# A change to a kernel

A Trainium2 kernel in Tile. Each change is traced through the code before it is run; then its result is given, and at the end why.

## The inputs

From the reference program:

~~~python
D_MODEL = 1024
BATCH = 1
SEQ = 256
DEPTH = 1
ATT_Q_HEADS = 8
ATT_KV_HEADS = 2
ATT_HEAD_DIM = 64
WINDOW = 128
ATT_BLOCK = 128
GLA_HEADS = 4
GLA_DK = 64
GLA_DV = 128
GLA_GATE_RANK = 16
GLA_GATE_NORMALIZER = 16.0
GLA_CHUNK = 64
N_EXPERTS = 32
TOP_K = 4
D_EXPERT = 1024
SWIGLU_LIMIT = 7.0
SWIGLU_ALPHA = 1.702
MOE_BLOCK = 128
NORM_EPS = 1e-6
ATT_WIDTH = ATT_Q_HEADS * ATT_HEAD_DIM
ATT_KV_WIDTH = ATT_KV_HEADS * ATT_HEAD_DIM
GLA_K_WIDTH = GLA_HEADS * GLA_DK
GLA_V_WIDTH = GLA_HEADS * GLA_DV
MIX_WIDTH = ATT_WIDTH + GLA_V_WIDTH
IN_SPLITS = (ATT_WIDTH, ATT_KV_WIDTH, ATT_KV_WIDTH, GLA_K_WIDTH, GLA_K_WIDTH, GLA_V_WIDTH, GLA_V_WIDTH, GLA_GATE_RANK)
IN_WIDTH = 2 * ATT_WIDTH + 2 * ATT_KV_WIDTH + 2 * GLA_K_WIDTH + 2 * GLA_V_WIDTH + GLA_GATE_RANK - ATT_WIDTH
D_FF = 2816
A_HEADS = 8
A_HEAD_DIM = 64
A_WIDTH = A_HEADS * A_HEAD_DIM
MOBA_BLOCK = 256
MOBA_TOPK = 3
Q_CHUNK = 64
G_GROUPS = 8
G_CHUNK = 128
G_WIDTH = 512
G_GROUP_DIM = G_WIDTH // G_GROUPS
def setup_inputs(seed=0):
    out = dict(first_inputs(seed))
    for name, value in second_inputs(seed + 1).items():
        if name != "x":
            out[name + "_2"] = value
    return out
def setup_inputs(seed=0):
    import zlib
    import numpy as np
    out = dict(_drawn_inputs(seed))
    spreads = {}
    factors = {'g_post_mix': 4.626,
     'g_post_ffn': 8.0,
     'g_gla_norm': 2.715,
     'sinks': 4.359,
     'b_router': 3.606,
     'b_mlp1': 7.807,
     'b_mlp2': 8.0,
     'ffn1_norm_2': 2.792,
     'mix_norm_2': 2.812,
     'gmlp_ln_g_2': 8.0,
     'gmlp_ln_b_2': 45.82,
     'gmlp_b_s_2': 3.798,
     'b_gate_2': 8.0,
     'ffn2_norm_2': 3.149}
    for name, (base, spread) in spreads.items():
        noise = np.random.default_rng([zlib.crc32(name.encode()), seed]).standard_normal(out[name].shape)
        drawn = base * np.exp(spread * noise) if base else spread * noise
        out[name] = __import__('jax').numpy.asarray(drawn.astype(out[name].dtype))
    for name, factor in factors.items():
        out[name] = (out[name] * factor).astype(out[name].dtype)
    return out
~~~

## The kernel

This version passes the check below. Parts that the changes do not touch are left out, as marked.

~~~python
from contextlib import ExitStack
import numpy as np
import concourse.bass as bass
import concourse.tile as tile
from concourse import mybir
from concourse.bass import ds
from concourse._compat import with_exitstack
F32 = mybir.dt.float32
F32R = mybir.dt.float32r
BF16 = mybir.dt.bfloat16
I32 = mybir.dt.int32
U32 = mybir.dt.uint32
AF = mybir.ActivationFunctionType
OP = mybir.AluOpType
AX = mybir.AxisListType
ET = mybir.EngineType
T = 256
D = 1024
KD = D // 128
NE = 32
CAP = 64
FF = 2816
NF = FF // 128
EPS = 1e-6
NEG = -3.0e38
# ... lines 26 to 33 stand in the diff
    nc = tc.nc
    dbg = dbg or {}
    def dump(name, ap):
        if name in dbg:
            nc.gpsimd.dma_start(dbg[name], ap)
    const = ctx.enter_context(tc.tile_pool(name="const", bufs=1))
    xpool = ctx.enter_context(tc.tile_pool(name="xres", bufs=2))
    ring = ctx.enter_context(tc.tile_pool(name="ring", bufs=1))
    rst = ctx.enter_context(ExitStack())
    mconst = rst.enter_context(tc.tile_pool(name="mconst", bufs=1))
    b13 = mconst.tile([128, 2 * D], BF16, name="b13")
    oh3 = mconst.tile([128, NE], BF16, name="oh3")
    b2 = mconst.tile([32, D], F32, name="b2")
    psA = ctx.enter_context(tc.tile_pool(name="psA", bufs=4, space=bass.MemoryType.PSUM))
    psW = ctx.enter_context(tc.tile_pool(name="psW", bufs=4, space=bass.MemoryType.PSUM))
    ctx.enter_context(tc.manual_schedule())
    def acc(name):
        return psA.tile([128, 512], F32, name=name, tag="acc")
    def wps(name):
        return psW.tile([128, 512], F32, name=name, tag="w")
    chunks = []
    state = {"loaded": 0}
    slots = [(ring, "chunk", NA, 10 ** 9)] * NA
    slot_of = {}
    tiles = {}
    where = {}
    def add(key, *parts):
        where[key] = len(chunks)
        chunks.append(parts)
    def load_more():
        while state["loaded"] < len(chunks) and slots:
            i = state["loaded"]
            s = slots.pop(0)
            if i >= s[3]:
# ... lines 68 to 71 left out
            for view, src in chunks[i]:
                nc.sync.dma_start(view(t), src)
            state["loaded"] += 1
    def raw(key):
        return tiles[where[key]]
    def done(key):
        slots.append(slot_of[where[key]])
        load_more()
# ... lines 80 to 103 left out
    for e in range(n_experts):
        for k in range(KD):
            add(("m1", e, k), (flat(2048), I["w_mlp1"][0, e, k * 128:(k + 1) * 128, :]))
        for k in range(4):
            add(("m2", e, k), (cols(2, 1024), I["w_mlp2"][0, e, k * 256:(k + 1) * 256, :]
# ... lines 109 to 128 left out
    x_tok = xpool.tile([128, 2, D], F32, name="x_tok", tag="x")
# ... lines 130 to 135 left out
    for name, n in names:
        row[name] = r
        src = I[name] if len(I[name].shape) == 1 else I[name][0]
        nc.scalar.dma_start(vecs[r:r + n, :], src.rearrange("(c p) -> c p", p=128))
# ... lines 140 to 144 left out
    def bcast(name, n, src):
        t = const.tile([128, n], F32, name=name)
        nc.scalar.dma_start(t, bass.AP(tensor=src.tensor, offset=src.offset, ap=[[0, 128], [1, n]]))
# ... lines 148 to 159 left out
    ident = const.tile([128, 128], F32, name="ident")
# ... lines 161 to 166 left out
    nc.vector.memset(avg, 1.0 / D)
    pat = [[1, 128]]
    nc.gpsimd.affine_select(ident, ones, pat, OP.is_equal, 0.0, base=0, channel_multiplier=-1)
    nc.gpsimd.affine_select(upper, ones, pat, OP.is_ge, 0.0, base=0, channel_multiplier=-1)
    nc.gpsimd.affine_select(strict, ones, pat, OP.is_gt, 0.0, base=0, channel_multiplier=-1)
# ... lines 172 to 176 left out
    for q in range(4):
        nc.vector.tensor_copy(fold[32 * q:32 * q + 32, :], ident[0:32, 0:32])
# ... lines 179 to 198 left out
    slot1 = iota("slot1", CAP, 1)
# ... lines 200 to 202 left out
    def transpose(dst, src):
        nc.tensor.transpose(dst, src, ident)
    def split(pool, src, shape, name, tag, bufs, hi_view=None):
        hi = pool.tile(shape, F32R, name=name + "h", tag=tag + "h", bufs=bufs)
        lo = pool.tile(shape, F32R, name=name + "l", tag=tag + "l", bufs=bufs)
        nc.scalar.activation(hi, src, AF.Copy)
        nc.vector.tensor_tensor(lo, src, hi.bitcast(F32), op=OP.subtract)
        return hi, lo
    def mm3(ps, wl, xl, nk, first=True, k0=0):
        (wh, wo), (xh, xo) = wl, xl
        for k in range(nk):
            for a, b in ((wh(k), xh[:, k0 + k, :]), (wh(k), xo[:, k0 + k, :]), (wo(k), xh[:, k0 + k, :])):
                nc.tensor.matmul(ps, a, b, start=first, stop=False, skip_group_check=True)
# ... lines 216 to 227 left out
    class Rstd:
# ... lines 229 to 231 left out
        def add(self, c, square):
            if self.p is None:
                self.p = self.ps("st")
            g = c % 4
            nc.tensor.matmul(self.p[32 * g:32 * g + 32, :T], avg[:, 0:32], square, start=(c < 4), stop=(c >= 4),
                             tile_position=(0, 32 * g), skip_group_check=True)
        def tokens(self):
# ... lines 239 to 242 left out
            for b in range(2):
                nc.tensor.matmul(q[:, b:b + 1], part[:, b * 128:(b + 1) * 128], over32[:, 0:1], start=(b == 0),
                                 stop=(b == 1), skip_group_check=True)
# ... lines 246 to 249 left out
        def rows(self):
            u = self.ps("st3")
            for b in range(2):
                nc.tensor.matmul(u[:, b * 128:(b + 1) * 128], self.y[:, b:b + 1].to_broadcast([128, 128]), ident,
                                 start=(b == 0), stop=(b == 1), skip_group_check=True)
            return u[:, :T]
    def gain_split(pool, x, gain):
        hi = pool.tile([128, KD, T], F32R, name="nhi", tag="nhi", bufs=1)
        lo = pool.tile([128, KD, T], F32R, name="nlo", tag="nlo", bufs=1)
        for c in range(KD):
            nc.scalar.activation(hi[:, c, :], x[:, c, :], AF.Copy, scale=gain(c))
# ... lines 261 to 263 left out
    def rstd_of(pool, x):
# ... lines 265 to 272 left out
        nc.vector.tensor_copy(rs, st.rows())
        return rs
    def down3(banks, w, xh, xl, first):
        wh, wl = w
        for c in range(KD):
# ... lines 278 to 280 left out
            for a, b in ((wh[:, cs], xh), (wh[:, cs], xl), (wl[:, cs], xh)):
                nc.tensor.matmul(o, a, b, start=f, stop=False, skip_group_check=True)
# ... lines 283 to 286 left out
    class Attention:
# ... lines 288 to 291 left out
        def scores(self, i):
            pool, qT, kT, mask = self.pool, self.qT, self.kT(i), self.mask
            ps = [wps("sc0"), wps("sc1")]
            for s in range(2):
                r = slice(64 * s, 64 * s + 64)
                nc.tensor.matmul(ps[s][:, 128:384], qT[r, i, 128:256], kT[r, :], start=True, stop=False,
                                 skip_group_check=True)
                nc.tensor.matmul(ps[s][:, 0:128], qT[r, i, 0:128], kT[r, 0:128], start=False, stop=True,
                                 skip_group_check=True)
# ... lines 301 to 307 left out
            if self.sink is not None:
                sb = self.sink[:, None, 2 * i:2 * i + 2].to_broadcast([128, 2, 2])
# ... lines 310 to 313 left out
            for h in range(2):
                for b, sl in ((0, slice(0, 128)), (1, slice(128, 384))):
                    nc.scalar.activation(S[:, h, sl], S[:, h, sl], AF.Exp, bias=nm[:, b, h:h + 1],
                                         accum_out=l[:, b, h:h + 1])
            if self.sink is not None:
                nc.vector.tensor_tensor(l, l, es, op=OP.add)
            nc.vector.reciprocal(rl, l)
            for b, sl in ((0, slice(0, 128)), (1, slice(128, 384))):
                n = sl.stop - sl.start
                nc.vector.tensor_tensor(S[:, :, sl], S[:, :, sl], rl[:, b, :][:, :, None].to_broadcast([128, 2, n]),
                                        op=OP.mult)
        def values(self, i):
            S = self.S.pop(i)
            PT = self.pool.tile([128, 2, 3, 128], F32, name="PT", tag="PT", bufs=1)
            for h in range(2):
# ... lines 329 to 331 left out
                nc.scalar.activation(PT[:, h], pt[:, :384].rearrange("p (s q) -> p s q", s=3), AF.Copy)
            po = wps("pvo")
            for b in range(2):
                for s in range(2):
# ... lines 336 to 338 left out
                    if b == 0:
                        nc.tensor.matmul(o[:, 0:256], v, PT[:, s, 0:2, :], start=True, stop=False, skip_group_check=True)
                    else:
                        nc.tensor.matmul(o[:, 128:256], v, PT[:, s, 2, :], start=False, stop=True,
                                         skip_group_check=True)
            nc.scalar.activation(self.hi[:, i, :], po[:, :T], AF.Copy)
            nc.vector.tensor_tensor(self.lo[:, i, :], po[:, :T], self.hi[:, i, :].bitcast(F32), op=OP.subtract)
    class Units:
        def __init__(self, pool, bufs, ahead):
            self.pool, self.bufs, self.ahead = pool, bufs, ahead
            self.items, self.got, self.next = [], {}, 0
        def plan(self, key, view, last, spec=None):
            self.items.append((key, view, last, spec))
        def emit_to(self, n):
            while self.next < min(n, len(self.items)):
                key, view, last, spec = self.items[self.next]
                src = view(raw(key))
                hi = self.pool.tile([128, 1024], F32R, name="uh", tag="uh", bufs=self.bufs)
                lo = self.pool.tile([128, 1024], F32R, name="ul", tag="ul", bufs=self.bufs)
                vh, vl = (hi, lo) if spec is None else (spec(hi), spec(lo))
                nc.scalar.activation(vh, src, AF.Copy)
                nc.vector.tensor_tensor(vl, src, vh.bitcast(F32), op=OP.subtract)
                self.got[self.next] = (hi, lo)
                self.next += 1
                if last:
                    done(key)
        def get(self, i):
            self.emit_to(i + 1 + self.ahead)
# ... lines 367 to 372 left out
    modT = const.tile([128, 48], F32, name="modT")
# ... lines 374 to 379 left out
    def twice(j):
        return lambda t: t.rearrange("p (k n) -> p k n", n=256)[:, :, j * 64:(j + 1) * 64][:, :, None, :] \
            .to_broadcast([128, KD, 2, 64])
# ... lines 383 to 386 left out
    with ExitStack() as ph:
        P = ph.enter_context(tc.tile_pool(name="pre", bufs=1, side="right"))
# ... lines 389 to 401 left out
        nc.tensor.transpose(p[:, 128:160], cvec, ident[0:32, 0:32])
# ... lines 403 to 419 left out
        def modulate(i, ks):
            if 0 in ks:
                modp[i] = acc("modp")
            p = modp[i]
            for k in ks:
                w = raw(("ada", i, k))
# ... lines 426 to 428 left out
                done(("ada", i, k))
        def modulated(i):
# ... lines 431 to 436 left out
            nc.vector.tensor_tensor(modT[:, 16 * i:16 * i + 16].rearrange("p (g b) -> p b g", g=4),
# ... lines 438 to 446 left out
        rs = st.rows()
        xn = sq
        for c in range(0, KD, 2):
            nc.vector.tensor_tensor(xn[:, c:c + 2, :], xT[:, c:c + 2, :], rs[:, None, :].to_broadcast([128, 2, T]),
# ... lines 451 to 453 left out
        dump("mod0", modT[:, 0:16])
        nc.vector.scalar_tensor_tensor(gs[:, 0, :], modT[:, 8:16], 1.0, vT[:, 0:8], op0=OP.add, op1=OP.mult)
        ts = {}
        for c in range(KD + 1):
            if c < KD:
                t = ts[c] = E.tile([128, T], F32, name="nt", tag="nt", bufs=3)
                nc.vector.tensor_scalar(t, xn[:, c, :], gs[:, 0, c:c + 1], modT[:, c:c + 1], op0=OP.mult, op1=OP.add)
                nc.scalar.activation(h1h[:, c, :], t, AF.Copy)
# ... lines 462 to 464 left out
        Z = S0.enter_context(tc.tile_pool(name="att", bufs=1, side="right"))
# ... lines 466 to 485 left out
        def to_tok(src, dst):
            pt = wps("tt")
            for b in range(2):
                transpose(pt[:, b * 128:(b + 1) * 128], src[:, b * 128:(b + 1) * 128])
            nc.vector.tensor_copy(dst, pt[:, :256].rearrange("p (b c) -> p b c", b=2))
        def logit_shift():
            p = wps("lb")
            for k in range(KD):
                nc.tensor.matmul(p[:, 0:NE], modT[:, 24 + k:25 + k].to_broadcast([128, 128]), w_rt[:, k, :],
                                 start=(k == 0), stop=(k == KD - 1))
            nc.vector.tensor_tensor(lbias, p[:, 0:NE], rout_b, op=OP.add)
        def first_biases():
            for n in range(0, 2 * D, 512):
# ... lines 499 to 509 left out
        nc.scalar.dma_start(b2, I["b_mlp2"][0])
        nc.gpsimd.memset(oh3[96:128, :], 0.0)
        nc.gpsimd.memset(b13[96:128, :], 0.0)
        for q in range(3):
            nc.gpsimd.tensor_copy(oh3[32 * q:32 * q + 32, :], ident[0:32, 0:32])
        bT = Z.tile([128, 8, 64], F32, name="bT")
        gl = Z.tile([128, 512], F32, name="gl")
        qs, ks, kd, qe = (Z.tile([128, 2, T], F32, name=n) for n in ("qs", "ks", "kd", "qe"))
# ... lines 518 to 526 left out
        def gla_gate():
# ... lines 528 to 533 left out
            for b in range(2):
                nc.tensor.matmul(pz[:, b * 256:(b + 1) * 256], gaT[:, b * 128:(b + 1) * 128], w_up,
                                 start=(b == 0), stop=False, skip_group_check=True)
# ... lines 537 to 539 left out
            nc.scalar.activation(ge, ge, AF.Ln, bias=1.0)
            nc.vector.scalar_tensor_tensor(gl, pz, 0.0, ge, op0=OP.min, op1=OP.subtract)
            nc.vector.tensor_scalar(gl, gl, 1.0 / 16.0, None, op0=OP.mult)
        def gla_sums():
            pb = wps("bp")
            for j in range(2):
                for b in range(2):
                    nc.tensor.matmul(pb[:, j * 256 + b * 128:j * 256 + (b + 1) * 128],
                                     gl[:, b * 256 + j * 128:b * 256 + (j + 1) * 128], ublk,
                                     start=(j == 0 and b == 0), stop=False, skip_group_check=True)
# ... lines 550 to 552 left out
        def gla_scale():
            def g64(t):
                return t.rearrange("p j (n t) -> p (j n) t", t=64)
            mid = bT[:, :, 31:32].to_broadcast([128, 8, 64])
            last = bT[:, :, 63:64].to_broadcast([128, 8, 64])
            for dst, src, a, b in ((qs, gqT, bT, mid), (ks, gkT, mid, bT), (kd, gkT, last, bT), (qe, gqT, bT, None)):
                t = Z.tile([128, 8, 64], F32, name="gexp", tag="gexp", bufs=2)
                if b is None:
# ... lines 561 to 564 left out
                nc.vector.tensor_tensor(g64(dst), g64(src), t, op=OP.mult)
        def gla_scores():
            for h in range(4):
                pa = wps("pa")
                r = slice(64 * (h % 2), 64 * (h % 2) + 64)
                for b in range(2):
                    t = slice(b * 128, (b + 1) * 128)
                    nc.tensor.matmul(pa[:, b * 128:(b + 1) * 128], ks[r, h // 2, t], qs[r, h // 2, t],
                                     start=(b == 0), stop=False, skip_group_check=True)
                nc.vector.copy_predicated(AT[:, h, :, :], ublk_i[:, None, :].to_broadcast([128, 2, 128]),
# ... lines 575 to 580 left out
        def gla_states():
            for n in range(3):
                pkv = wps("pkv")
                r = slice(64 * (n % 2), 64 * (n % 2) + 64)
                for j in range(2):
                    nc.tensor.matmul(pkv[:, j * 256:(j + 1) * 256], kdt[r, n // 2, j, :],
                                     gv[r, n // 2, j * 256:(j + 1) * 256], start=(j == 0), stop=False,
                                     skip_group_check=True)
# ... lines 589 to 598 left out
        def gla_out(b):
            po = wps("po")
            for h in range(4):
                nc.tensor.matmul(po[:, h * 128:(h + 1) * 128], AT[:, h, b, :], gv[:, b, h * 128:(h + 1) * 128],
                                 start=(h == 0), stop=False, skip_group_check=True)
            for j in range(2):
                for c in range(2):
# ... lines 606 to 608 left out
                    nc.tensor.matmul(po[64 * c:64 * c + 64, j * 256:(j + 1) * 256], qe[:, j, n * 64:(n + 1) * 64],
                                     sts[:, n - 1, j, :], start=False, stop=False, skip_group_check=True)
            nc.scalar.activation(o_sb[:, b], po.rearrange("p (h v) -> p h v", h=4), AF.Copy)
# ... lines 612 to 621 left out
        def gla_end(h):
# ... lines 623 to 625 left out
            of = Z.tile([128, T], F32, name="of", tag="of", bufs=2)
            nc.vector.scalar_tensor_tensor(of, pt[:, :T], 0.5, sgT[:, h, :], op0=OP.mult, op1=OP.mult)
            nc.scalar.activation(mixh[:, 4 + h, :], of, AF.Copy)
# ... lines 629 to 634 left out
        def m(i, *ks):
            return lambda: modulate(i, ks)
        after = {
            6: pieces(gla_gate, lambda: A.scores(0), m(1, 0, 1)),
            7: pieces(gla_sums, lambda: A.scores(1)),
            8: pieces(lambda: A.values(0), m(1, 2, 3)),
            9: pieces(lambda: A.scores(2)),
            10: pieces(gla_scale, lambda: A.values(1), m(1, 4, 5, 6, 7)),
# ... lines 643 to 651 left out
        for u in range(19):
            ps = wps("proj")
            mm3(ps[:, :T], pair(U.get(u)), (h1h, h1l), KD)
            if u < 4:
                nc.scalar.activation(qT[:, u, :], ps[:, :T], AF.Copy)
            elif u < 6:
                nc.scalar.activation(kT[:, u - 4, :], ps[:, :T], AF.Copy)
            elif u == 6 or 11 <= u < 15:
                tmp = Y.tile([128, T], F32, name="vtmp", tag="vtmp", bufs=2)
                nc.scalar.activation(tmp, ps[:, :T], AF.Copy)
                tr.append((tmp, av if u == 6 else gv[:, :, (u - 11) * 128:(u - 10) * 128]))
            elif u < 9:
                nc.scalar.activation(gkT[:, u - 7, :], ps[:, :T], AF.Copy)
            elif u < 11:
                nc.scalar.activation(gqT[:, u - 9, :], ps[:, :T], AF.Copy, scale=0.125)
# ... lines 667 to 673 left out
                after[u]()
        S1.close()
        S3 = ph.enter_context(ExitStack())
        Y = S3.enter_context(tc.tile_pool(name="wout", bufs=1, side="right"))
        more_slots(rst, "ringb", NB, state["moe_end"])
        gla_norm()
        nc.vector.tensor_tensor(gs[:, 1, :], modT[:, 16:24], vT[:, 8:16], op=OP.mult)
        nc.vector.scalar_tensor_tensor(gs[:, 2, :], modT[:, 32:40], 1.0, vT[:, 16:24], op0=OP.add, op1=OP.mult)
        nc.vector.tensor_tensor(gs[:, 3, :], modT[:, 40:48], vT[:, 24:32], op=OP.mult)
        U = Units(Y, 2, 1)
        for j in range(4):
            rows2(U, ("out", j))
        y_ps = [acc("y") for _ in range(4)]
        for k in range(8):
            if k == 2:
                for h in range(4):
                    gla_end(h)
                dump("mixT", mixh.bitcast(F32))
            down3(y_ps, U.get(k), mixh[:, k, :], mixl[:, k, :], k == 0)
        S3.close()
        S0.close()
    with ExitStack() as ph:
        P = ph.enter_context(tc.tile_pool(name="moe", bufs=1, side="right"))
        RS = ph.enter_context(ExitStack())
        R = RS.enter_context(tc.tile_pool(name="route", bufs=1, side="right"))
        more_slots(rst, "ringc", NC, state["moe_end"])
        hth = P.tile([128, 2, D], F32R, name="hth")
        htl = P.tile([128, 2, D], F32R, name="htl")
        q1 = P.tile([128, 2, NE], F32, name="q1")
        gt2 = P.tile([128, 2, NE, 2], F32, name="gt2")
        nit = P.tile([128, NE], I32, name="nit")
        def select(qsl, n, tag="sel", bufs=2):
            sel = P.tile([128, 2, n, CAP], F32R, name="sel", tag=tag, bufs=bufs)
            for b in range(2):
# ... lines 708 to 737 stand in the diff
        for q in range(4):
            nc.scalar.activation(ysq[:, 2 * q:2 * q + 2, :], y_ps[q].rearrange("p (a t) -> p a t", a=2), AF.Square)
            st.add(2 * q, ysq[:, 2 * q, :])
            st.add(2 * q + 1, ysq[:, 2 * q + 1, :])
        for c in range(KD):
            nc.scalar.activation(yg[:, c, :], y_ps[c // 2][:, (c % 2) * 256:(c % 2) * 256 + 256], AF.Copy,
                                 scale=gs[:, 1, c:c + 1])
        st.tokens()
        rs = st.rows()
        x1 = xpool.tile([128, KD, T], F32, name="x1", tag="x")
        st = Rstd(R, wps)
        pl = wps("pl")
        for c in range(0, KD, 2):
            cs = slice(c, c + 2)
            nc.vector.tensor_tensor(yg[:, cs, :], yg[:, cs, :], rs[:, None, :].to_broadcast([128, 2, T]), op=OP.mult)
            nc.vector.tensor_tensor(x1[:, cs, :], yg[:, cs, :], xT[:, cs, :], op=OP.add)
            nc.scalar.activation(ysq[:, cs, :], x1[:, cs, :], AF.Square)
            for k in (c, c + 1):
                nc.scalar.activation(yg[:, k, :], x1[:, k, :], AF.Copy, scale=gs[:, 2, k:k + 1])
                st.add(k, ysq[:, k, :])
                g = k % 4
                nc.tensor.matmul(pl[32 * g:32 * g + 32, :T], w_rt[:, k, :], yg[:, k, :], start=(k < 4), stop=(k >= 4),
                                 tile_position=(0, 32 * g), skip_group_check=True)
        dump("x1T", x1)
        lpart = R.tile([128, T], F32, name="lpart")
        nc.scalar.activation(lpart, pl[:, :T], AF.Copy)
        yt = st.tokens()
        pl = wps("pl2")
        for b in range(2):
            nc.tensor.matmul(pl[:, b * 32:(b + 1) * 32], lpart[:, b * 128:(b + 1) * 128], fold, start=(b == 0),
                             stop=(b == 1), skip_group_check=True)
        rt = R.tile([128, 2, NE], F32, name="rt")
        for b in range(2):
# ... lines 771 to 774 left out
        for q in range(2):
            for b in range(2):
                for c in range(4):
                    transpose(pts[2 * q + b][:, c * 128:(c + 1) * 128], yg[:, q * 4 + c, b * 128:(b + 1) * 128])
                nc.scalar.activation(hth[:, b, q * 512:(q + 1) * 512], pts[2 * q + b], AF.Copy, scale=yt[:, b:b + 1])
        v8 = R.tile([128, 2, 8], F32, name="v8")
        i8 = R.tile([128, 2, 8], U32, name="i8")
        if8 = R.tile([128, 2, 8], F32, name="if8")
        for b in range(2):
            nc.vector.max(v8[:, b, :], rt[:, b, :])
        for b in range(2):
            nc.vector.max_index(i8[:, b, :], v8[:, b, :], rt[:, b, :])
        nc.vector.tensor_copy(if8, i8)
        oh = R.tile([128, 2, 4, NE], F32, name="oh")
        M = R.tile([128, 2, NE], F32, name="M")
        for b in range(2):
            nc.vector.tensor_tensor(oh[:, b], iota_e[:, None, :].to_broadcast([128, 4, NE]),
                                    if8[:, b, 0:4][:, :, None].to_broadcast([128, 4, NE]), op=OP.is_equal)
        for b in range(2):
            nc.vector.tensor_reduce(M[:, b, :], oh[:, b].rearrange("p k e -> p e k"), axis=AX.X, op=OP.add)
        pp = wps("pp")
        nc.tensor.matmul(pp[:, 0:32], strict, M[:, 0, :], start=True, stop=False, skip_group_check=True)
        nc.tensor.matmul(pp[:, 32:64], ones, M[:, 0, :], start=False, stop=False, skip_group_check=True)
        nc.tensor.matmul(pp[:, 32:64], strict, M[:, 1, :], start=False, stop=False, skip_group_check=True)
        nc.tensor.matmul(pp[:, 64:96], ones, M[:, 0, :], start=False, stop=False, skip_group_check=True)
        nc.tensor.matmul(pp[:, 64:96], ones, M[:, 1, :], start=False, stop=True, skip_group_check=True)
        ex = R.tile([128, 2, 4], F32, name="ex")
        es = R.tile([128, 2, 2], F32, name="esum")
        nc.vector.tensor_tensor(ex, v8[:, :, 0:4], v8[:, :, 0:1].to_broadcast([128, 2, 4]), op=OP.subtract)
        nc.scalar.activation(ex, ex, AF.Exp)
        nc.vector.scalar_tensor_tensor(q1, pp[:, 0:64].rearrange("p (b e) -> p b e", b=2), 1.0, M,
                                       op0=OP.add, op1=OP.mult)
        sel0 = group_select(0)
        for q in range(2):
            for b in range(2):
# ... lines 810 to 816 stand in the diff
        nc.vector.tensor_tensor(ex, ex, es[:, 1, :][:, :, None].to_broadcast([128, 2, 4]), op=OP.mult)
        for b in range(2):
            nc.vector.tensor_tensor(og[:, b], oh[:, b], ex[:, b, :][:, :, None].to_broadcast([128, 4, NE]), op=OP.mult)
            nc.vector.tensor_reduce(gt2[:, b, :, 1], og[:, b].rearrange("p k e -> p e k"), axis=AX.X, op=OP.add)
            nc.vector.tensor_copy(gt2[:, b, :, 0], tokid[:, b:b + 1].to_broadcast([128, NE]))
        ni = R.tile([128, 2, NE], F32, name="ni")
        nc.vector.tensor_scalar(ni[:, 0, :], pp[:, 64:96], float(CAP) + 0.5, None, op0=OP.is_gt)
        for j in range(2, T // CAP):
            nc.vector.tensor_scalar(ni[:, 1, :], pp[:, 64:96], float(j * CAP) + 0.5, None, op0=OP.is_gt)
            nc.vector.tensor_tensor(ni[:, 0, :], ni[:, 0, :], ni[:, 1, :], op=OP.add)
        nc.vector.tensor_copy(nit, ni[:, 0, :])
        gd = R.tile([128, 2, NE], F32, name="gd")
        gT = P.tile([32, T], F32, name="gT")
        nc.vector.tensor_copy(gd, gt2[:, :, :, 1])
        pt = wps("gtp")
        for b in range(2):
            transpose(pt[0:32, b * 128:(b + 1) * 128], gd[:, b, :])
        nc.scalar.activation(gT, pt[0:32, :T], AF.Copy)
        dump("gT", gT)
        RS.close()
        more_slots(rst, "ringd", ND, state["moe_end"])
        o_ps = [acc("moe_o") for _ in range(4)]
        def o_view(c):
            return o_ps[c // 2][:, (c % 2) * 256:(c % 2) * 256 + 256]
        def slots_of(e, sel, j, tg, sg):
            pm = wps("pm")
            for b in range(2):
                for c in range(2):
                    nc.tensor.matmul(pm[64 * c:64 * c + 64, 0:2], sel[:, b, j, :].bitcast(F32), gt2[:, b, e, :],
                                     start=(b == 0), stop=(b == 1), skip_group_check=True)
            nc.vector.tensor_copy(tg, pm[:, 0:2])
            if sg is not None:
                nc.vector.tensor_scalar(sg, iota_t, pm[:, 0:1], None, op0=OP.is_equal)
        def up_start(us, e):
            for r in range(2):
                for c in range(2):
                    nc.tensor.matmul(us[r][64 * c:64 * c + 64, :], oh3[:, e:e + 1].to_broadcast([128, CAP]),
                                     b13[:, (2 * r + c) * 512:(2 * r + c + 1) * 512], start=True, stop=False,
                                     skip_group_check=True)
        def up_k(us, w, k, xg, j):
            for r in range(2):
                for c in range(2):
                    nc.tensor.matmul(us[r][64 * c:64 * c + 64, :], xg[:, k, j * CAP:(j + 1) * CAP],
                                     w[:, (2 * r + c) * 512:(2 * r + c + 1) * 512], start=False,
                                     stop=(k == KD - 1), skip_group_check=True)
        def glu(us):
            a_sb = P.tile([128, 2, 256], F32, name="a_sb", tag="a_sb", bufs=2)
            for r in range(2):
                uv = us[r].rearrange("p (f s) -> p f s", s=2)
                g = P.tile([128, 256], F32, name="g", tag="g", bufs=2)
                s = P.tile([128, 256], F32, name="s", tag="s", bufs=2)
                l = P.tile([128, 256], F32, name="l", tag="l", bufs=2)
                nc.vector.tensor_scalar(g, uv[:, :, 0], 7.0, None, op0=OP.min)
                nc.scalar.activation(s, g, AF.Sigmoid, scale=1.702)
                nc.vector.tensor_scalar(l, uv[:, :, 1], -7.0, 7.0, op0=OP.max, op1=OP.min)
                nc.vector.tensor_tensor(g, g, s, op=OP.mult)
                nc.vector.scalar_tensor_tensor(a_sb[:, r, :], l, 1.0, g, op0=OP.add, op1=OP.mult)
            return a_sb
        def turn(a_sb, aT):
            pt = wps("apt")
            for r in range(2):
                for h in range(2):
                    transpose(pt[:, (2 * r + h) * 128:(2 * r + h + 1) * 128], a_sb[:, r, h * 128:(h + 1) * 128])
                nc.scalar.activation(aT[:, r * 256:(r + 1) * 256], pt[:, r * 256:(r + 1) * 256], AF.Copy)
        def down_q(yp, w, q, aT):
            r, c = q // 2, q % 2
            for h in range(2):
                for dh in range(2):
                    nc.tensor.matmul(yp[64 * dh:64 * dh + 64, :],
# ... lines 886 to 900 stand in the diff
        tgx = P.tile([128, 2], F32, name="tgx")
        aTx = P.tile([128, 512], F32, name="aTx")
        xgx = P.tile([128, KD, CAP], F32, name="xgx")
        def next_slots(e):
# ... lines 905 to 911 stand in the diff
            return sg
        def further(e):
            next_slots(e)
            us = [wps("u0"), wps("u1")]
            up_start(us, e)
# ... lines 917 to 923 stand in the diff
            turn(glu(us), aTx)
# ... lines 925 to 983 stand in the diff
        og = E.tile([128, KD, T], F32, name="og2")
        st = Rstd(E, wps)
        for q in range(4):
            nc.scalar.activation(osq[:, 2 * q:2 * q + 2, :], o_ps[q].rearrange("p (a t) -> p a t", a=2), AF.Square)
            st.add(2 * q, osq[:, 2 * q, :])
            st.add(2 * q + 1, osq[:, 2 * q + 1, :])
        for c in range(KD):
            nc.scalar.activation(og[:, c, :], o_view(c), AF.Copy, scale=gs[:, 3, c:c + 1])
        st.tokens()
        rs = st.rows()
        x2 = xpool.tile([128, KD, T], F32, name="x2", tag="x")
        for c in range(0, KD, 2):
            cs = slice(c, c + 2)
            nc.vector.tensor_tensor(og[:, cs, :], og[:, cs, :], rs[:, None, :].to_broadcast([128, 2, T]), op=OP.mult)
            nc.vector.tensor_tensor(x2[:, cs, :], og[:, cs, :], x1[:, cs, :], op=OP.add)
        dump("x2T", x2)
    with ExitStack() as ph:
        P = ph.enter_context(tc.tile_pool(name="blk2", bufs=1, side="right"))
        U = Units(P, 5, 3)
        def halves(key):
            U.plan(key, whole(0), False, k128)
            U.plan(key, whole(1), True, k128)
        def rows2(key):
            U.plan(key, lambda t: t[:, 0:1024], False)
            U.plan(key, lambda t: t[:, 1024:2048], True)
        order = {}
        def reg(name):
            order[name] = len(U.items)
        def plan_ffn(n):
            seq = []
            for f in range(NF):
                seq.append(("gu", f))
                if f:
                    seq.append(("d", f - 1))
            seq.append(("d", NF - 1))
            for kind, f in seq:
                p, a = divmod(f, 2)
# ... lines 1021 to 1028 left out
        def ffn(n, x, gain, seq, x_out):
# ... lines 1030 to 1032 left out
            for kind, f in seq:
                if kind == "gu":
# ... lines 1035 to 1037 left out
                    if rs is None:
# ... lines 1039 to 1041 left out
                    nc.vector.tensor_tensor(gu, ps.rearrange("p (a t) -> p a t", a=2),
                                            rs[:, None, :].to_broadcast([128, 2, T]), op=OP.mult)
# ... lines 1044 to 1047 left out
                else:
                    if dps is None:
# ... lines 1050 to 1082 left out
        with ExitStack() as mx:
# ... lines 1084 to 1091 left out
            m2 = mx.enter_context(ExitStack())
            W = m2.enter_context(tc.tile_pool(name="mix2a", bufs=1, side="right"))
# ... lines 1094 to 1096 left out
            m3 = m2.enter_context(ExitStack())
# ... lines 1098 to 1115 left out
            def to_tok2(src, dst):
                pt = wps("tt2")
                for b in range(2):
                    transpose(pt[:, b * 128:(b + 1) * 128], src[:, b * 128:(b + 1) * 128])
# ... lines 1120 to 1122 left out
            for j in IN2:
                for a in range(2):
                    kind, i = divmod(2 * j + a, 4)
                    ps = wps("z2")
                    mm3(ps[:, :T], pair(U.get(order[("in2", j, a)])), xn, KD)
                    if rs is None:
# ... lines 1129 to 1152 left out
                if j == IN2[5]:
                    for q in range(2):
# ... lines 1155 to 1157 left out
                        nc.scalar.activation(wT[:, q * 4:q * 4 + 4, :], pt.rearrange("p (g i) -> p g i", g=4), AF.Copy)
# ... lines 1159 to 1174 left out
            for i in range(4):
                pm = wps("mx")
                for s in range(2):
                    nc.tensor.matmul(pm[64 * s:64 * s + 64, :T], ident[0:32, 2 * i + s:2 * i + s + 1].to_broadcast([32, 64]),
                                     bs[:, None, :].to_broadcast([32, 2, 128]), start=True, stop=False,
                                     skip_group_check=True)
                for b in range(2):
                    for s in range(2):
                        g = 2 * i + s
                        nc.tensor.matmul(pm[64 * s:64 * s + 64, b * 128:(b + 1) * 128], vg[:, b, g * 64:(g + 1) * 64],
                                         wT[:, g, :], start=False, stop=False, skip_group_check=True)
                t = W3.tile([128, T], F32, name="gmt", tag="gmt", bufs=2)
                nc.vector.tensor_tensor(t, pm[:, :T], ug[:, i, :], op=OP.mult)
                nc.scalar.activation(gmh[:, i, :], t, AF.Copy)
# ... lines 1189 to 1191 left out
            W3 = m2.enter_context(tc.tile_pool(name="mix2c", bufs=1, side="right"))
            A = Attention(W3, q2, lambda i: k2[:, i, :], v2, lambda h: 64 * h, mask2, None, ath, atl)
            A.scores(0)
            for j in range(8):
                for a in range(2):
# ... lines 1197 to 1200 left out
                    nc.scalar.activation(gts[:, c, :], gts[:, c, :], AF.Tanh, scale=0.5, bias=hb[:, c:c + 1])
# ... lines 1202 to 1206 left out
            m2.close()
# ... lines 1208 to 1210 left out
            for s, act in (("bg", (gmh, gml)), ("ba", (ath, atl))):
                for j in range(2):
                    for a in range(2):
                        u = U.get(order[(s, j, a)])
                        for o in range(2):
# ... lines 1216 to 1221 left out
                            else:
# ... lines 1223 to 1225 left out
                                nc.scalar.activation(mgh[:, c, :], gts[:, c, :], AF.Copy)
# ... lines 1227 to 1252 left out
        o_tok = P.tile([128, 2, D], F32, name="o_tok", tag="sq", bufs=1)
        for b in range(2):
            for q in range(2):
                sl = slice(q * 512, (q + 1) * 512)
                if q:
                    nc.scalar.activation(o_tok[:, b, sl], pts[2 * b + q], AF.Copy, scale=y[:, b:b + 1])
# ... lines 1259 to 1282 left out
~~~

## The check

Each version is built for the chip and then run in the instruction-level simulator with its race detector on. The run must end, and the outputs must be finite and agree with the reference within bounds. A version can fail by a data race, a semaphore race, a deadlock, NaN or inf, wrong values, a read of memory that it has not written, or a refusal by the build. The simulator fills memory that was never written with NaN and refuses most reads of bytes that still belong to an earlier tile. Tile gives a tile its slot at its first write; tiles of one tag take their slots in the order in which the code first writes them, while other ready work may be reordered; a deadlock over slots is found when the kernel is built.

## Change 1, to the kernel above

~~~diff
--- before.py
+++ after.py
@@ -26,8 +26,8 @@
 GB = 2
 NA = 4
 NB = 2
-NC = 4
-ND = 2
+NC = 3
+ND = 3
 IN2 = (6, 7, 8, 9, 0, 1, 2, 3, 4, 5)
 @with_exitstack
 def body(ctx: ExitStack, tc: tile.TileContext, I, out, dbg=None, n_experts=NE):
@@ -708,30 +708,35 @@
                 nc.vector.tensor_tensor(sel[:, b, 0:n, :], slot1[:, None, :].to_broadcast([128, n, CAP]),
                                         qsl(b).to_broadcast([128, n, CAP]), op=OP.is_equal)
             return sel
-        def gather(sel, n, xg=None):
-            if xg is None:
-                xg = P.tile([128, KD, n * CAP], F32, name="xg", tag="xg", bufs=2)
+        def gather_rows(sel, n):
             w = n * CAP
-            for c in range(0, KD, 2):
+            xr = P.tile([128, D], F32, name="xr", tag="xr", bufs=1)
+            for q in range(2):
+                p = wps("xrp")
+                f = True
+                for b in range(2):
+                    for h in (hth, htl):
+                        nc.tensor.matmul(p[0:w, :], sel[:, b, 0:n, :], h[:, b, q * 512:(q + 1) * 512], start=f, stop=False,
+                                         skip_group_check=True)
+                        f = False
+                nc.scalar.activation(xr[0:w, q * 512:(q + 1) * 512], p[0:w, :], AF.Copy)
+            return xr
+        def gather_cols(xr, n, xg):
+            w = n * CAP
+            for q in range(0, KD, 4):
                 p = wps("xgp")
-                f = True
-                for a in range(2):
-                    for b in range(2):
-                        for h in (hth, htl):
-                            nc.tensor.matmul(p[:, a * w:(a + 1) * w], h[:, b, (c + a) * 128:(c + a + 1) * 128],
-                                             sel[:, b, 0:n, :], start=f, stop=False, skip_group_check=True)
-                            f = False
-                for a in range(2):
-                    nc.scalar.activation(xg[:, c + a, 0:w], p[:, a * w:(a + 1) * w], AF.Identity,
-                                         bias=modT[:, 24 + c + a:25 + c + a])
-            return xg
+                for c in range(4):
+                    nc.tensor.transpose(p[:, c * w:(c + 1) * w], xr[0:w, (q + c) * 128:(q + c + 1) * 128], ident[0:w, 0:w])
+                nc.vector.tensor_tensor(xg[:, q:q + 4, 0:w], p[:, 0:4 * w].rearrange("p (c s) -> p c s", c=4),
+                                        modT[:, 24 + q:28 + q][:, :, None].to_broadcast([128, 4, w]), op=OP.add)
+        def group_size(gi):
+            return min(GB, n_experts - gi * GB)
         def group_select(gi):
             e0 = gi * GB
-            n = min(GB, n_experts - e0)
+            n = group_size(gi)
             return select(lambda b: q1[:, b, e0:e0 + n][:, :, None], n)
-        def group(gi):
-            sel = group_select(gi)
-            return sel, gather(sel, min(GB, n_experts - gi * GB))
+        def group_tile(gi):
+            return P.tile([128, KD, group_size(gi) * CAP], F32, name="xg", tag="xg", bufs=2)
         ysq = R.tile([128, KD, T], F32, name="ysq")
         yg = R.tile([128, KD, T], F32, name="yg")
         st = Rstd(R, wps)
@@ -810,7 +815,9 @@
                 sl = slice(q * 512, (q + 1) * 512)
                 nc.vector.scalar_tensor_tensor(htl[:, b, sl], pts[2 * q + b], yt[:, b:b + 1],
                                                hth[:, b, sl].bitcast(F32), op0=OP.mult, op1=OP.subtract)
-        cur = sel0, gather(sel0, min(GB, n_experts))
+        xg0 = group_tile(0)
+        gather_cols(gather_rows(sel0, group_size(0)), group_size(0), xg0)
+        cur = sel0, xg0
         og = R.tile([128, 2, 4, NE], F32, name="og")
         nc.vector.tensor_reduce(es[:, 0, :], ex, axis=AX.X, op=OP.add)
         nc.vector.reciprocal(es[:, 1, :], es[:, 0, :])
@@ -886,15 +893,17 @@
                                      aT[:, (2 * r + h) * 128 + c * 64:(2 * r + h) * 128 + (c + 1) * 64],
                                      w[:, h * 1024 + dh * 512:h * 1024 + (dh + 1) * 512],
                                      start=(q + h == 0), stop=(q + h == 4), skip_group_check=True)
-        def spread(yp, tg, sg):
-            yh = P.tile([128, 512], F32R, name="yh", tag="yh", bufs=1)
-            yl = P.tile([128, 512], F32R, name="yl", tag="yl", bufs=1)
+        def rows_out(yp, tg, tag="y"):
+            yh = P.tile([128, 512], F32R, name="yh", tag=tag + "h", bufs=1)
+            yl = P.tile([128, 512], F32R, name="yl", tag=tag + "l", bufs=1)
             nc.scalar.activation(yh, yp, AF.Copy, scale=tg[:, 1:2])
             nc.vector.scalar_tensor_tensor(yl, yp, tg[:, 1:2], yh.bitcast(F32), op0=OP.mult, op1=OP.subtract)
+            return yh, yl
+        def spread(rows, sg):
             for dd in range(4):
                 for dh in range(2):
                     p = slice(64 * dh, 64 * dh + 64)
-                    for y in (yh, yl):
+                    for y in rows:
                         nc.tensor.matmul(o_view(dh * 4 + dd), y[p, dd * 128:(dd + 1) * 128], sg[p, :],
                                          start=False, stop=False, skip_group_check=True)
         NX = T // CAP - 1
@@ -905,7 +914,7 @@
             nc.vector.tensor_scalar(q1[:, :, e:e + 1], q1[:, :, e:e + 1], -float(CAP), None, op0=OP.add)
             sel = select(lambda b: q1[:, b, e:e + 1][:, :, None], 1, "sel1", 1)
             slots_of(e, sel, 0, tgx, None)
-            gather(sel, 1, xgx)
+            gather_cols(gather_rows(sel, 1), 1, xgx)
         def rows_of(tg):
             sg = P.tile([128, T], F32R, name="sg1", tag="sg1", bufs=1)
             nc.vector.tensor_scalar(sg, iota_t, tg[:, 0:1], None, op0=OP.is_equal)
@@ -917,7 +926,7 @@
             def load(key):
                 w = P.tile([128, 2048], F32, name="wx", tag="wx", bufs=1)
                 for view, src in chunks[where[key]]:
-                    nc.sync.dma_start(view(w), src)
+                    nc.gpsimd.dma_start(view(w), src)
                 return w
             for k in range(KD):
                 up_k(us, load(("m1", e, k)), k, xgx, 0)
@@ -925,59 +934,74 @@
             yp = wps("yp")
             for q in range(4):
                 down_q(yp, load(("m2", e, q)), q, aTx)
-            spread(yp, tgx, rows_of(tgx))
+            spread(rows_out(yp, tgx, "yx"), rows_of(tgx))
+        def slot_tiles(e, sel, j):
+            tg = P.tile([128, 2], F32, name="tg", tag="tg", bufs=2)
+            sg = P.tile([128, T], F32R, name="sg", tag="sg", bufs=2)
+            slots_of(e, sel, j, tg, sg)
+            return tg, sg
         ng = -(-n_experts // GB)
-        for gi in range(ng):
-            nxt = None
-            for j in range(min(GB, n_experts - gi * GB)):
-                e = gi * GB + j
-                if j == GB - 1 and gi + 1 < ng:
-                    nxt = group(gi + 1)
-                tg = P.tile([128, 2], F32, name="tg", tag="tg", bufs=2)
-                sg = P.tile([128, T], F32R, name="sg", tag="sg", bufs=2)
-                aT = P.tile([128, 512], F32, name="aT", tag="aT", bufs=2)
-                slots_of(e, cur[0], j, tg, sg)
-                more = nc.values_load(nit[0:1, e:e + 1], min_val=0, max_val=NX)
+        ahead = late = None
+        nxt = slot_tiles(0, cur[0], 0)
+        for e in range(n_experts):
+            gi, j = divmod(e, GB)
+            tg, sg = nxt
+            aT = P.tile([128, 512], F32, name="aT", tag="aT", bufs=2)
+            more = nc.values_load(nit[0:1, e:e + 1], min_val=0, max_val=NX)
+            with tc.If(more > 0):
+                next_slots(e)
+            vs = [wps("v0"), wps("v1")]
+            us = [wps("u0"), wps("u1")]
+            up_start(us, e)
+            for h in range(2):
+                ks = range(4 * h, 4 * h + 4)
+                for k in ks:
+                    up_k(us, raw(("m1", e, k)), k, cur[1], j)
+                if h:
+                    a_sb = glu(us)
                 with tc.If(more > 0):
-                    next_slots(e)
-                us = [wps("u0"), wps("u1")]
-                vs = [wps("v0"), wps("v1")]
-                up_start(us, e)
-                for h in range(2):
-                    ks = range(4 * h, 4 * h + 4)
+                    if h == 0:
+                        up_start(vs, e)
                     for k in ks:
-                        up_k(us, raw(("m1", e, k)), k, cur[1], j)
+                        up_k(vs, raw(("m1", e, k)), k, xgx, 0)
                     if h:
-                        a_sb = glu(us)
-                    with tc.If(more > 0):
-                        if h == 0:
-                            up_start(vs, e)
-                        for k in ks:
-                            up_k(vs, raw(("m1", e, k)), k, xgx, 0)
-                        if h:
-                            turn(glu(vs), aTx)
-                    for k in ks:
-                        done(("m1", e, k))
-                turn(a_sb, aT)
-                if e == 0:
-                    for c in range(KD):
-                        nc.tensor.matmul(o_view(c), b2[:, c * 128:(c + 1) * 128], gT, start=(c % 2 == 0), stop=False,
-                                         skip_group_check=True)
+                        turn(glu(vs), aTx)
+                for k in ks:
+                    done(("m1", e, k))
+                if h == 0:
+                    if late is not None:
+                        spread(*late)
+                    else:
+                        for c in range(KD):
+                            nc.tensor.matmul(o_view(c), b2[:, c * 128:(c + 1) * 128], gT, start=(c % 2 == 0), stop=False,
+                                             skip_group_check=True)
+            if j == 0 and gi + 1 < ng:
+                nsel = group_select(gi + 1)
+                xr = gather_rows(nsel, group_size(gi + 1))
+            if e + 1 < n_experts:
+                nxt = slot_tiles(e + 1, (cur if j < GB - 1 else ahead)[0], (e + 1) % GB)
+            turn(a_sb, aT)
+            yp = wps("yp")
+            for q in range(4):
+                down_q(yp, raw(("m2", e, q)), q, aT)
+            late = rows_out(yp, tg), sg
+            if j == 0 and gi + 1 < ng:
+                xg = group_tile(gi + 1)
+                gather_cols(xr, group_size(gi + 1), xg)
+                ahead = nsel, xg
+            if j == GB - 1:
+                cur = ahead
+            with tc.If(more > 0):
                 yp = wps("yp")
                 for q in range(4):
-                    down_q(yp, raw(("m2", e, q)), q, aT)
-                spread(yp, tg, sg)
-                with tc.If(more > 0):
-                    yp = wps("yp")
-                    for q in range(4):
-                        down_q(yp, raw(("m2", e, q)), q, aTx)
-                    spread(yp, tgx, rows_of(tgx))
-                    with tc.If(more > 1):
-                        with tc.For_i(1, more, 1):
-                            further(e)
-                for q in range(4):
-                    done(("m2", e, q))
-            cur = nxt
+                    down_q(yp, raw(("m2", e, q)), q, aTx)
+                spread(rows_out(yp, tgx, "yx"), rows_of(tgx))
+                with tc.If(more > 1):
+                    with tc.For_i(1, more, 1):
+                        further(e)
+            for q in range(4):
+                done(("m2", e, q))
+        spread(*late)
         rst.close()
         E = ph.enter_context(tc.tile_pool(name="moe_end", bufs=1, side="right"))
         osq = E.tile([128, KD, T], F32, name="osq")
~~~

### Trace

1. The diff, in order.
   - `NC` goes 4→3 and `ND` 2→3, counting ring slots.
   - `gather` becomes `gather_rows` (tag `xr` bufs=1, two `xrp` banks) and `gather_cols` (`xgp` banks, DVE add of `modT`). `group_size` and `group_tile` (tag `xg` bufs=2) are new.
   - The first gather uses them.
   - `spread` splits into `rows_out` (tags `yh/yl` or `yxh/yxl`, bufs=1) and `spread(rows, sg)`.
   - `next_slots` uses the new gather.
   - `load` moves from sync to gpsimd.
   - The expert loop is flattened. `slot_tiles` runs one expert ahead, `spread` one expert late, and the next group is selected at j == 0.

2. Ring: are 12 slots still there? NA+NB+NC+ND is 4+2+3+3 = 12, where it was 4+2+4+2. One expert has 8 `m1` and 4 `m2` chunks, so 12. `done` still follows use, k 0..3, k 4..7, then m2, in load order. During routing one fewer is prefetched, and nothing there consumes expert chunks. No wait cycle follows.

3. Space. `xr` is 1024·4 = 4 KiB; `yxh`+`yxl` add 2·2 KiB; the `moe` pool grows 8 KiB. In the routing phase NC gives 8 KiB back, so the sum is unchanged. After `RS.close()` the ring is the same 12 slots and the pool is 8 KiB larger.
   The printed `route` tiles (`ysq` and `yg` 8 KiB each; `lpart`, `oh`, `og` 1 KiB each; smaller ones) come to about 20 KiB plus Rstd's temporaries. `ringd` now asks 24 KiB of that region, so a few KiB of slack are needed. The `const` tiles are partly left out, so the total cannot be formed. This stays a residual risk.

4. `gather_rows`, n=2, w=128. Stationary `sel[:, b, 0:n, :]` is [128,128] F32R, moving `h[:, b, q*512:(q+1)*512]` is [128,512] F32R, and output `p[0:w, :]` is 512 fp32, exactly one 2 KiB bank. Only the first of four matmuls has `start`; the other three add onto the same columns. The Trainium skill's PSUM page says a first_mm clears bank × written quadrants, then matmuls without it accumulate where bits are set, which fits. For n=1, w=64 writes two quadrants and ACT reads `p[0:w, :]` only. `xr[0:w]` is written in full over both q halves, and no row beyond w is read.

5. `gather_cols`. Transpose input `xr[0:w, 128 columns]` with `ident[0:w, 0:w]` gives [128,w] at `p[:, c*w:(c+1)*w]`; four of them fill 512 columns at w=128 and 256 at w=64. Does a later transpose that clears bits hurt an earlier one? The PSUM page says bits are cleared, not data, and nothing accumulates here.
   DVE takes one PSUM input and `modT[:, 24+q:28+q]` from SBUF, which is legal. Old bias was column 24+c+a for chunk c+a; new is 24+q+c for chunk q+c. Slot order j·64+s matches `xg[:, k, j*CAP:(j+1)*CAP]`. One-hot rows yield hi+lo, the same values as before. Empty slots give zero rows plus shift, again as before.

6. First gather: `htl` is written by the preceding loop, `sel0` before that. `pp` stays live until `ni`, leaving three `w` slots, while `xrp`, `xrp`, `xgp`, `xgp` each end after one evacuation. `slot_tiles(0, cur[0], 0)` runs after `gt2` is complete.

7. Loop by hand.
   - e=0 (gi=0, j=0): `late` is None, so the b2 matmuls open `o_ps` at h=0, `start=(c % 2 == 0)` for each bank, before any spread. `nsel` for group 1 takes the second `sel` slot, `nxt` is from `cur[0]` index 1, then rows_out(0), then `xg` of group 1.
   - e=1 (j=1): spread(0), `nxt` from `ahead[0]` index 0, rows_out(1), `cur = ahead`.
   - e=2: `nsel` of group 2 needs group 0's `sel`, last read by `slot_tiles` at e=0. Group 2's `xg` needs group 0's, last read by `up_k` at e=1. Both are free.
   - e=30: gi+1 = ng, so no gather; `nxt` from `cur` index 1. e=31: no `nxt`. After the loop `spread(*late)` adds expert 31. Every expert is spread once.

8. Double buffers under the delay. Can `sg` with bufs=2 cycle? `sg(e+1)` is first written in trip e after `spread(*late)` has read `sg(e-1)`; slots held are e and e+1. `tg(e+1)` replaces `tg(e-1)`, last read by rows_out(e-1). `yh/yl` with bufs=1 are rewritten by rows_out(e) after spread(e-1) in the same trip. The If path keeps its own `yx` tags, so the held `yh/yl` are not requested there. Closed by that tag argument.

9. `xr` with bufs=1: in a j==0 trip it is written after the h loop and read by `gather_cols(xr, ...)` before the tail If. Between them stand `slot_tiles`, `turn`, `down_q` and `rows_out`, none requesting `xr`. The conditional `next_slots` lies at the trip's top and `further` at its tail, both outside this interval.

10. The `w` tag has 4 slots. `vs` is named before `us`, but slots go at first write: `up_start(us, e)` comes first, `up_start(vs, e)` second. With all four held at h=0, `spread(*late)` uses only `o_ps`. At h=1 `glu(us)` precedes the If, so two slots free before `apt` in `turn(glu(vs), aTx)`. Later `xrp`, `pm`, `apt`, `yp`, `xgp` are each evacuated; no more than four are needed.

11. `q1`: `next_slots` subtracts CAP from column e only; `group_select(gi+1)` reads columns of later experts, so the earlier select sees untouched values. `tgx`, `xgx`, `aTx` are written under the same `more > 0` that guards their reads.

12. gpsimd `load`: destination `wx` is SBUF fp32, a plain copy that the Trainium skill's DMA page allows from GpSimd. Tile tracks `wx` between DMA and `up_k`; the queue change removes no hand-written wait.

13. Weighing: no printed line gives a wrong index, a missing writer or a slot cycle. The riskiest new access is the delayed `spread(*late)` on `sg` and `yh/yl`; it closes because it precedes `slot_tiles` and `rows_out` in each trip. The unformed space sum is the main doubt. The forecast is a pass.

Verdict before the run: it passes the check (chance of passing: 80 in 100).

### Result

The version passed the check.

## Why change 1 passed

A near version deadlocked:

~~~text
DeadlockException: Deadlock detected!
Tile yh_2311 (needed by I-2293, BassTileConditionalBlock from kernel.py::992) is waiting for a slot of tag 'yh' (without tag= or offset=, a tile's tag is its name) of pool 'moe' (bufs=2); only 1 of that tag's slots is held (by yh_2289), but this control-flow block can't start until as many are free as its body uses.
If the tiles on a line above must be live at the same time, raise bufs= for their tag or give some of them another tag.
  line 1301, in kernel: with tile.TileContext(nc) as tc:
~~~

From that version to this one (the hunks that bear on the fault; 2 others are left out):

~~~diff
--- before.py
+++ after.py
@@ -894,7 +894,7 @@
                                      w[:, h * 1024 + dh * 512:h * 1024 + (dh + 1) * 512],
                                      start=(q + h == 0), stop=(q + h == 4), skip_group_check=True)
-        def rows_out(yp, tg):
-            yh = P.tile([128, 512], F32R, name="yh", tag="yh", bufs=2)
-            yl = P.tile([128, 512], F32R, name="yl", tag="yl", bufs=2)
+        def rows_out(yp, tg, tag="y"):
+            yh = P.tile([128, 512], F32R, name="yh", tag=tag + "h", bufs=1)
+            yl = P.tile([128, 512], F32R, name="yl", tag=tag + "l", bufs=1)
             nc.scalar.activation(yh, yp, AF.Copy, scale=tg[:, 1:2])
             nc.vector.scalar_tensor_tensor(yl, yp, tg[:, 1:2], yh.bitcast(F32), op0=OP.mult, op1=OP.subtract)
@@ -935,5 +935,5 @@
             for q in range(4):
                 down_q(yp, load(("m2", e, q)), q, aTx)
-            spread(rows_out(yp, tgx), rows_of(tgx))
+            spread(rows_out(yp, tgx, "yx"), rows_of(tgx))
         def slot_tiles(e, sel, j):
             tg = P.tile([128, 2], F32, name="tg", tag="tg", bufs=2)
@@ -990,9 +986,15 @@
                 down_q(yp, raw(("m2", e, q)), q, aT)
             late = rows_out(yp, tg), sg
+            if j == 0 and gi + 1 < ng:
+                xg = group_tile(gi + 1)
+                gather_cols(xr, group_size(gi + 1), xg)
+                ahead = nsel, xg
+            if j == GB - 1:
+                cur = ahead
             with tc.If(more > 0):
                 yp = wps("yp")
                 for q in range(4):
                     down_q(yp, raw(("m2", e, q)), q, aTx)
-                spread(rows_out(yp, tgx), rows_of(tgx))
+                spread(rows_out(yp, tgx, "yx"), rows_of(tgx))
                 with tc.If(more > 1):
                     with tc.For_i(1, more, 1):
~~~

The delayed spread is where it could most easily break. `late = rows_out(yp, tg), sg` keeps `yh` and `yl` of expert e live until `spread(*late)` in trip e+1, and the tail `tc.If(more > 0)` stands between them.

In the near version the conditional called `rows_out(yp, tgx)` with the same tags `yh`/`yl`, bufs=2, and its body also holds `further(e)`, which calls `rows_out` again. The message gives the rule: the block "can't start until as many are free as its body uses", and "only 1 of that tag's slots is held (by yh_2289)". One of two slots was free, so the body's demand must be more than one. The holder, likely the `late` pair, is released only by a spread that the code places after the block, so the wait never ends.

Here `rows_out(yp, tgx, "yx")` puts the conditional and `further` on `yxh`/`yxl`, which nothing outside them holds. The main path's `yh`/`yl`, bufs=1, are then requested only by the next `rows_out(yp, tg)`, after `spread(*late)` in that trip.

The same hunk also adds the `gather_cols`, `ahead` and `cur` lines before the block; the message names only `yh`, so those edits are not shown to matter.

On a chip. No chip run of this version is shown, and a pass in the simulator leaves that open.

The trace in hindsight. Step 8 decided it: "the held `yh/yl` are not requested there" is the separation that the near version lacked. It argued from the tags without the whole-block demand stated in the message.

Step 7 holds: at e=2 group 0's `sel` was last read at e=0 and group 0's `xg` at e=1, so both slots are free for group 2. Step 3's recount holds: 4 KiB for `xr`, 2·2 KiB for the `yx` pair, 8 KiB in all, and one ring slot of 2048 fp32 is 8 KiB.

Its space total rested on left-out lines; the build's acceptance settles that doubt. Step 12's queue change is also settled for the build; whether the simulator ran `further`, which alone holds that load, is not shown.

To carry over. When a tile is kept live across a Tile conditional block, check whether the block's body requests the same tag, counting all slots that the body uses, nested loop included, against those left free at its start.
